# A change to a kernel

A Trainium2 kernel in raw Bass. Each change is traced through the code before it is run; then its result is given, and at the end why.

## The inputs

From the reference program:

~~~python
D_MODEL = 1024
BATCH = 1
SEQ = 256
DEPTH = 1
N_HEADS_A = 8
N_KV_HEADS_A = 2
HEAD_DIM_A = 64
IDX_HEADS = 8
IDX_DIM = 64
TOPK_MAX = 256
Q_BLOCK = 128
CONV_CH = 512
CONV_WIDTH = 31
N_MEM = 256
MEM_HEADS = 4
MEM_HEAD_DIM = 128
N_BRANCHES = 3
N_GROUPS = 4
EXPERTS_PER_GROUP = 8
N_EXPERTS = N_GROUPS * EXPERTS_PER_GROUP
TOP_K_INNER = 2
D_FF_EXPERT = 256
ROPE_THETA = 10000.0
EPS = 1e-6
SPLIT_SIZES = (
    N_HEADS_A * HEAD_DIM_A,
    N_KV_HEADS_A * HEAD_DIM_A,
    N_KV_HEADS_A * HEAD_DIM_A,
    IDX_HEADS * IDX_DIM,
    IDX_DIM,
    IDX_HEADS,
    2 * CONV_CH,
    MEM_HEADS * MEM_HEAD_DIM,
    N_BRANCHES * D_MODEL,
)
IN_COLS = sum(SPLIT_SIZES)
DEPTH_2 = 2
HEAD_DIM = 64
MIX_WIDTH = D_MODEL
ATT_Q_HEADS = (MIX_WIDTH // 2) // HEAD_DIM
ATT_KV_HEADS = 2
ATT_GROUP = ATT_Q_HEADS // ATT_KV_HEADS
ATT_WIDTH = ATT_Q_HEADS * HEAD_DIM
ATT_KV_WIDTH = ATT_KV_HEADS * HEAD_DIM
WINDOW = 128
BLOCK = 128
RWKV_HEADS = (MIX_WIDTH // 4) // HEAD_DIM
N_MOD = 9
def setup_inputs(seed=0):
    out = dict(first_inputs(seed))
    for name, value in second_inputs(seed + 1).items():
        if name != "x":
            out[name + "_2"] = value
    return out
def setup_inputs(seed=0):
    import zlib
    import numpy as np
    out = dict(_drawn_inputs(seed))
    spreads = {}
    factors = {'b_gate': 8.0,
     'ln_b': 4.933,
     'g_mem': 3.443,
     'g_qm': 8.0,
     'g_km': 3.572,
     'b_re': 8.0,
     'att_q_gain_2': 7.604,
     'att_k_gain_2': 7.569,
     'att_sinks_2': 12.271,
     'rwkv_w_w2_2': 8.0,
     'rwkv_a0_2': 3.63,
     'rwkv_a_w2_2': 4.054,
     'rwkv_k_k_2': 2.67,
     'rwkv_gn_w_2': 3.482,
     'rwkv_gn_b_2': 21.868}
    for name, (base, spread) in spreads.items():
        noise = np.random.default_rng([zlib.crc32(name.encode()), seed]).standard_normal(out[name].shape)
        drawn = base * np.exp(spread * noise) if base else spread * noise
        out[name] = __import__('jax').numpy.asarray(drawn.astype(out[name].dtype))
    for name, factor in factors.items():
        out[name] = (out[name] * factor).astype(out[name].dtype)
    return out
~~~

## The kernel

This version passes the check below. Parts that the changes do not touch are left out, as marked.

~~~python
import math
from contextlib import ExitStack
from dataclasses import dataclass
import numpy as np
import concourse.bass as bass
from concourse import mybir
P = 128
D = 1024
KD = D // P
T = 256
NT = T // P
EPS = 1e-6
# ... lines 13 to 19 left out
N_GROUP = 4
PER_GROUP = N_EXP // N_GROUP
TAPS = 31
LAYERS = 2
D_FF = 2816
CHUNK = 64
SLOTS = 6
SLAB = 2048
RING = 7
ADA_BLOCKS = 9 * D // P
KB = 256
# ... lines 31 to 34 left out
    ones = np.ones((P, P), np.float32)
    p = np.arange(P)
    half = (p[:, None] // 64 == p[None, :] // 64).astype(np.float32)
# ... lines 38 to 61 left out
    small = np.zeros((P, 8), np.float32)
# ... lines 63 to 65 left out
    parts = dict(eye=eye, ones=ones, small=small, half=half, rot=rot, dup0=dup0, dup1=dup1, cos=cos,
                 sin=sin, causal0=causal0, causal1=causal1, window1=window1, strict=strict, incl=incl,
                 reset=reset, before=(p[:, None] < p[None, :]).astype(np.float32),
                 iota=np.tile(p.astype(np.float32), (P, 1)), **{f"level{n}": v for n, v in enumerate(levels)})
# ... lines 70 to 73 left out
    return np.ascontiguousarray(np.concatenate(list(parts.values()), axis=1)), where
# ... lines 75 to 80 left out
SEMAPHORES = {
# ... lines 82 to 105 left out
    "uhi_ready": "the high part of half of a unit's up weights", "dhi_ready": "that of its down weights",
    "gt_hi": "a step's turned activations, high part (or whole, for a gathered tile)",
# ... lines 108 to 116 stand in the diff
    "qka_normed": "queries and key, normed", "rl_used": "rectified logits are used", "qa_roped": "queries, rotated",
    "ka_roped": "key, rotated", "dsa_mask": "the mask of selected keys", "qkm_normed": "memory queries and keys, normed",
# ... lines 119 to 154 left out
    for seg, members in enumerate(kinds):
        here, s0 = [], s
# ... lines 157 to 201 left out
def build(nc, a, out, dbg=None):
    F = mybir.dt.float32
# ... lines 204 to 209 left out
    with ctx:
        def sb(name, shape):
            return ctx.enter_context(nc.sbuf_tensor(name, shape, F))
        S = {name: ctx.enter_context(nc.semaphore(name)) for name in SEMAPHORES}
# ... lines 214 to 221 left out
        ada = sb("ada", [P, LAYERS * 72])
# ... lines 223 to 226 left out
        lora_g = sb("lora_g", [P, LAYERS, T])
        modg = sb("modg", [P, LAYERS * 6, KD])
# ... lines 229 to 234 stand in the diff
        rsB = sb("rsB", [P, 512])
        silu_at = nc.sbuf_base
        silu = sb("silu", [P, 2, T])
        gu = sb("gu", [P, 2, T])
# ... lines 239 to 245 stand in the diff
        region = sb("region", [P, region_n])
        bank = [ctx.enter_context(nc.psum_tensor(f"bank{i}", [P, 512], F)) for i in range(8)]
        def C(name, lo=0, hi=None):
            at, w = CW[name]
            return const[:, at + lo:at + (w if hi is None else hi)]
# ... lines 251 to 263 left out
        B1 = layout(0, memh=(8, T), qi=(4, T), ki=(T,), wi=(NT, 8), ka=(T,), kdup=(2, T), va=(NT, P), qa=(4, T),
                    u=(4, 30 + T), ug=(4, T), y=(4, T), qm=(4, T), km=(4, T), vm=(NT, 512),
                    gate=(24, T), oa=(4, T), amask=(NT, T), score=(NT, T), pick=(NT, T),
# ... lines 267 to 273 left out
        def parts_at(name, shape, offset):
            return nc.alloc_sbuf_tensor_at(name, [P, *shape], FR, offset=offset)
        def over(name, view, shape=(SLAB,)):
            return parts_at(name, shape, region_at + 4 * (view.offset - region[:, 0:1].offset))
        slab_low = [parts_at(f"slab_low{n}", [SLAB], slab_at + 4 * SLAB * n) for n in range(SLOTS)]
        def zone(at, n):
            return region[:, at:at + n]
        def split_zone(name, at, shape):
            return parts_at(name, shape, region_at + 4 * at)
        d_raw = [zone(8 * KB * x, SLAB) for x in range(2)]
# ... lines 284 to 289 stand in the diff
        perm = perm_r[:, :, :].bitcast(F)
        elog = zone(27 * KB, NT * N_EXP).rearrange("p (t e) -> p t e", t=NT)
        second = zone(27 * KB + NT * N_EXP, NT * PER_GROUP).rearrange("p (t e) -> p t e", t=NT)
        permT = zone(28 * KB, (N_GROUP - 1) * T).rearrange("p (i t) -> p i t", i=N_GROUP - 1)
# ... lines 294 to 300 stand in the diff
        gT_lo = [parts_at(f"gT_lo{b}", [2, T], silu_at + 4096 * b + 2048) for b in range(2)]
        gT_few = [nc.alloc_sbuf_tensor_at(f"gT_few{b}", [P, 2, P], F, offset=silu_at + 4096 * b)
                  for b in range(2)]
        act_s, gu_s = lnt[:, 0:T], lnt[:, T:2 * T]
        gu_f = [rsB[:, x * T:(x + 1) * T] for x in range(2)]
# ... lines 306 to 316 stand in the diff
        B2["C1T"] = flat_praw[:, 0:1024].rearrange("p (a b) -> p a b", a=2)
        B2["C2T"] = flat_praw[:, 1024:2048].rearrange("p (a b) -> p a b", a=2)
# ... lines 319 to 392 left out
        ring = []
        for_act, for_dve = [], []
        low_used = []
        up_slab = []
        UNITS, SLOTS_OF = plan()
# ... lines 398 to 405 left out
            return sum(1 for x in UNITS[:u + 1] if x.split)
# ... lines 407 to 413 stand in the diff
                [members[0].halves[0] + r + 2] if r > 2 else []
            return [x for x in h if chained or x <= members[-1].halves[1]]
# ... lines 416 to 418 left out
        GROUPS = [(t, h) for t in range(NT) for h in (0, 1, 4, 5)]
        MEM_GROUPS = [(t, h) for t in range(NT) for h in (0, 2)]
# ... lines 421 to 426 left out
        def _(pe):
            w = Seen()
            n_slab = [0]
            def mm(o, lhsT, rhs, start=False):
                return nc.tensor.matmul(o, lhsT, rhs, start=start, stop=True, skip_group_check=True)
            def product(consumer):
                n = len(ring)
                if n >= RING:
                    who, k = ring[n - RING]
                    if who:
                        pe.wait_ge(S["read_by_" + who], k)
                b = n % RING
                ring.append((consumer, sum(r == consumer for r, _ in ring) + 1))
                if consumer:
                    (for_act if consumer == "act" else for_dve).append(b)
                return bank[b]
# ... lines 443 to 447 left out
            def ring_free(b):
                who, k = next((r for n, r in reversed(list(enumerate(ring))) if n % RING == b), (None, 0))
                if who:
                    pe.wait_ge(S["read_by_" + who], k)
# ... lines 452 to 515 left out
            def keep_warm(n):
                ps = product(None)
                for _ in range(n):
                    mm(ps[:, 0:T], C("ones"), const[:, 0:T], True)
            def norm_sum(kc=KD):
                ps = product("act")
                for j in range(kc):
                    if j % 2 == 0:
                        pe.wait_ge(S["sq"], w("sq"))
                    m = mm(ps[:, 0:T], C("ones"), sq[:, j, :], j == 0)
                m.then_inc(S["for_act"], 1)
# ... lines 527 to 577 left out
            def up_mm(unit, t, s, kc):
# ... lines 579 to 582 left out
                hi = w_hi[h % 3][:, :].rearrange("p (k c) -> p k c", k=4)[:, k, :]
                lo = slab_low[up_slab[h][0]][:, :].rearrange("p (k c) -> p k c", k=4)[:, k, :]
                if unit.kind == "few":
                    cols = slice((unit.group - 1) * P, unit.group * P)
                    a_hi, a_lo = hg_hi[:, kc, cols], hg_lo[:, kc, cols]
                else:
                    cols = slice(t * P, (t + 1) * P)
# ... lines 590 to 594 left out
            def ffn_mm(unit, j, s, kc):
                h = unit.halves[j]
                if kc == 0:
                    pe.wait_ge(S["ulo_ready"], h + 1)
                hi = w_hi[h % 3][:, :].rearrange("p (k c) -> p k c", k=KD)[:, kc, :]
                lo = slab_low[up_slab[h][0]][:, :].rearrange("p (k c) -> p k c", k=KD)[:, kc, :]
                for ab in range(2):
                    o, cols = place(s)[:, ab * T:(ab + 1) * T], slice(ab * P, (ab + 1) * P)
                    mm(o, hi[:, cols], h_hi[:, kc, :], kc == 0 and ab == 0)
# ... lines 604 to 609 stand in the diff
                    n_slab[0] += 1
                    up_slab.append((slot, w(f"slab{slot}_in", 16)))
                    slab_end.append(half_used(h))
            def bank_free(s, seg):
# ... lines 614 to 617 left out
                if unit.kind == "ffn":
                    pe.wait_ge(S["gut"], old + 1)
# ... lines 620 to 735 left out
            def ffn(seg):
                quiet()
# ... lines 738 to 760 stand in the diff
                while len(ring) % RING:
                    ring.append((None, 0))
            pe.wait_ge(S["const_in"], w("const_in", 16))
            def to_features(src, sem):
                pe.wait_ge(S[sem], w(sem, 16))
                for kc in range(0, KD, 2):
# ... lines 767 to 770 left out
                    m.then_inc(S["for_act"], 1)
            def to_columns(n):
                ps = product("act")
                transpose(ps[:, 0:ROW_COUNTS[n]], rows[n][0:ROW_COUNTS[n], :]).then_inc(S["for_act"], 1)
# ... lines 775 to 937 left out
            for group in ((0, 1), (2,)):
# ... lines 939 to 942 left out
                m.then_inc(S["for_act"], 1)
# ... lines 944 to 950 left out
            m.then_inc(S["for_dve"], 1)
# ... lines 952 to 962 stand in the diff
                    key_value()
                    short = projection(hT, 4, "act")
# ... lines 965 to 970 left out
                    m.then_inc(S["for_act"], 1)
# ... lines 972 to 1135 left out
                    for b in range(KD):
# ... lines 1137 to 1142 left out
                                   j == 0)
# ... lines 1144 to 1151 stand in the diff
            for t in range(NT):
                for x in range(2):
# ... lines 1154 to 1157 left out
                    m.then_inc(S["for_act"], 1)
        @block.scalar
        def _(act):
# ... lines 1161 to 1164 left out
            def tables(name):
                if table[0] != name:
                    nc.scalar.preload_act_table_set(name)
                    table[0] = name
            LNEXP, SIG, SILU = "natural_log_exp_and_others", "sigmoid_and_others", "silu_and_others"
            def take():
                act.wait_ge(S["for_act"], w("for_act"))
                return bank[next(banks)]
# ... lines 1173 to 1175 left out
            def link(ins):
                ins.then_inc(S["act_step"], 1)
                act.wait_ge(S["act_step"], w("act_step"))
# ... lines 1179 to 1184 left out
            def rsqrt_of(ps_ap, dst, scale, bias, sem=None):
                n = ps_ap.shape[-1]
                if "rs" in w.n:
                    act.wait_ge(S["rs"], w.n["rs"])
                w("rs")
                ins = nc.scalar.activation(lnt[:, 0:n], ps_ap, ACT.Ln, scale=scale, bias=bias)
                read(ins)
                act.wait_ge(S["read_by_act"], w.n["read_by_act"])
                if "rs" in started:
                    act.wait_ge(S["rs_used"], w("rs_used"))
                started.add("rs")
                nc.scalar.activation(dst, lnt[:, 0:n], ACT.Exp, scale=-0.5).then_inc(S[sem], 1)
# ... lines 1197 to 1200 left out
            def norm(glu_next=False, parts=None, shift=None):
                tables(LNEXP)
                for x in range(0, KD, 2):
                    act.wait_ge(S["x_ready"], w("x_ready", 2))
                    nc.scalar.activation(sq[:, x:x + 2, :], xT[:, x:x + 2, :], ACT.Square).then_inc(S["sq"], 1)
                rsqrt_of(take()[:, 0:T], rsB[:, 0:T], 1.0 / D, C("small", 0, 1), "rs")
                if glu_next:
                    split_h(shift=shift)
                else:
                    split_h(parts)
                    split_slab(mix_hi, 2)
# ... lines 1212 to 1255 left out
            def up_high(h):
# ... lines 1257 to 1261 left out
                nc.scalar.activation(w_hi[h % 3][:, :], slab[slot][:, :], ACT.Copy).then_inc(S["uhi_ready"], 1)
            def down_high(unit):
# ... lines 1264 to 1266 left out
                if k >= 0:
                    act.wait_ge(S["down_done"], k + 1)
                nc.scalar.activation(d_hi[x][:, :], d_raw[b], ACT.Copy).then_inc(S["dhi_ready"], 1)
            low_slabs = iter(low_used)
            def split_slab(w_hi, k):
# ... lines 1272 to 1290 stand in the diff
                def turned_high(s):
# ... lines 1292 to 1294 left out
                    if unit.u >= 2:
                        act.wait_ge(S["down_done"], unit.u - 1)
                    src = place(s)[:, 0:T].rearrange("p (a b) -> p a b", a=2)
                    dst = gT_hi[b][:, :, t * P:(t + 1) * P] if unit.split else gT_few[b][:, :, :]
                    nc.scalar.activation(dst, src, ACT.Copy).then_inc(S["gt_hi"], 1)
                def copy_y(i):
                    act.wait_ge(S["down_done"], next(u.u for u in members if u.group == i and u.x == 7) + 1)
                    if i > 1:
                        act.wait_ge(S["scattered"], i - 1)
# ... lines 1304 to 1308 left out
                for unit, t, s, pending in SLOTS_OF[0]:
# ... lines 1310 to 1323 left out
                    if s == 0:
                        act.wait_ge(S["c_in"], 16)
                        nc.scalar.activation(c_act, c_act, ACT.Silu).then_inc(S["c_act"], 1)
                up_high(members[-1].halves[1] + 3)
                copy_y(N_GROUP - 1)
            def ffn(seg, chained):
                tables(SILU)
                members = [u for u in UNITS if u.seg == seg]
                s0, h0 = members[0].steps[0], members[0].halves[0]
                def hidden_high(s):
                    unit = unit_of(s)
                    b, j = unit.u % 2, s - unit.steps[0]
# ... lines 1336 to 1346 stand in the diff
                        up_high(h)
# ... lines 1348 to 1432 left out
            def gate(c):
                evac(B1["gate"][:, c, :], func=ACT.Sigmoid, bias=col("b_gate", c))
# ... lines 1435 to 1478 left out
            for t in range(NT):
                m = nc.scalar.activation(route("e21", t, 1), route("e8", t, 8)[:, 1:2], ACT.Exp,
                                         bias=route("nv1", t, 1))
# ... lines 1482 to 1490 left out
            evac(permT[:, 2, :])
# ... lines 1492 to 1499 stand in the diff
                    split_slab(mix_hi, k)
# ... lines 1501 to 1585 left out
                nc.scalar.activation(sq[:, 0:2, :], V["W"], ACT.Square).then_inc(S["yc_sq"], 1)
                rsqrt_of(take()[:, 0:512], rsB[:, 0:512], 1.0 / 64, C("small", 1, 2), "rs")
                act.wait_ge(S["mix_ready"], l + 1)
# ... lines 1589 to 1595 stand in the diff
                    evac(hT[:, 4 * t + 2 * x:4 * t + 2 * x + 2, :].rearrange("p a b -> p (a b)"), 512)
            act.wait_ge(S["read_by_act"], w.n["read_by_act"])
# ... lines 1598 to 1602 left out
        def _(dve):
# ... lines 1604 to 1606 left out
            def take():
                dve.wait_ge(S["for_dve"], w("for_dve"))
                return bank[next(banks)]
# ... lines 1610 to 1612 left out
            def step(ins):
                ins.then_inc(S["dve_step"], 1)
                w("dve_step")
            def later(k=0):
                dve.wait_ge(S["dve_step"], w.n["dve_step"] - k)
            def link(ins):
                step(ins)
                later()
            def norm(src, gain, dst, sem="hn", bias=None, split=False, hi=h_hi, lo=h_lo):
                dve.wait_ge(S["rs"], w("rs"))
                for j in range(KD + 3):
                    if j < KD:
                        ins = V_.scalar_tensor_tensor(dst[:, j, :], src[:, j, :], gain(j), rsB[:, 0:T],
                                                      ALU.mult, ALU.mult)
                        if bias is None:
                            ins.then_inc(S[sem], 1)
                        else:
                            step(ins)
                    if bias is not None and 1 <= j <= KD:
                        later(1 if j < KD else 0)
                        V_.tensor_scalar(dst[:, j - 1, :], dst[:, j - 1, :], bias(j - 1), None, ALU.add)\
                            .then_inc(S[sem], 1)
                    if j == KD:
                        dve.wait_ge(S[sem], w(sem, KD))
                        dve.sem_inc(S["rs_used"], 1)
                    if split and j >= 3:
                        dve.wait_ge(S["h_high"], w("h_high"))
                        V_.tensor_tensor(lo[:, j - 3, :], hT[:, j - 3, :], hi[:, j - 3, :].bitcast(F),
                                         ALU.subtract).then_inc(S["h_split"], 1)
            def router_low(first, end):
                for j in range(first, end):
# ... lines 1644 to 1661 stand in the diff
                slot = up_slab[h][0]
                dve.wait_ge(S["uhi_ready"], h + 1)
                V_.tensor_tensor(slab_low[slot][:, :], slab[slot][:, :], w_hi[h % 3][:, :].bitcast(F), ALU.subtract)\
                    .then_inc(S["ulo_ready"], 1)
# ... lines 1666 to 1670 left out
            def scale_rs(dst, gain_col, nb):
                dve.wait_ge(S["rs"], w("rs"))
# ... lines 1673 to 1720 left out
            def attend(groups, *args, **kw):
                scaled, probabilities = attention(groups, *args, **kw)
# ... lines 1723 to 1732 left out
            def ada_piece(seg, p):
                l, c0, _, rate = ADA_PLAN[seg]
                o, r = 72 * l + c0 + p, p % (2 * rate)
                part = (ffn_ada if seg else moe_ada)[r]
# ... lines 1737 to 1743 stand in the diff
                    else:
                        dve.wait_ge(S[name], k)
                    if gate is None:
# ... lines 1747 to 1756 stand in the diff
                def hidden(s):
                    unit = unit_of(s)
                    t = s - unit.steps[0]
                    dve.wait_ge(S["silu_ready"], s + 1)
                    if s:
                        dve.wait_ge(S["tr_done"], s)
                    c = route("cfull", t, 8)[:, unit.x:unit.x + 1] if unit.kind == "full" else \
                        cg[:, (unit.group - 1) * 8 + unit.x:(unit.group - 1) * 8 + unit.x + 1]
                    V_.scalar_tensor_tensor(gu_s, act_s, c, place(s)[:, T:2 * T], ALU.mult, ALU.mult)\
                        .then_inc(S["gut"], 1)
                def turned_low(s):
# ... lines 1768 to 1772 left out
                    cols = slice(t * P, (t + 1) * P)
# ... lines 1774 to 1784 left out
                for unit, t, s, pending in SLOTS_OF[0]:
                    use = ada_slot(0, s)
                    if s == 1:
                        dve.wait_ge(S["c_act"], w("c_act"))
# ... lines 1789 to 1798 left out
                    if unit is not None and s == unit.steps[-1]:
                        up_low(unit.halves[1] + 2)
# ... lines 1801 to 1808 stand in the diff
                def hidden(s):
                    dve.wait_ge(S["silu_ready"], s + 1)
# ... lines 1811 to 1816 stand in the diff
                    dve.wait_ge(S["gt_hi"], s + 1)
                    V_.tensor_tensor(gT_lo[b][:, j, :], gu_f[s % 2], gT_hi[b][:, j, :].bitcast(F), ALU.subtract)\
                        .then_inc(S["gt_lo"], 1)
                for unit, j, s, pending in SLOTS_OF[seg]:
                    r = s - s0
# ... lines 1822 to 1828 stand in the diff
                        up_low(h)
# ... lines 1830 to 1838 left out
                        ada_piece(seg, p)
# ... lines 1840 to 1846 stand in the diff
                dve.wait_ge(S["ada_step"], ada_before(1 + 2 * l if 0 in parts else 2 + 2 * l))
                made = slice(at + lo, at + lo + n)
                link(V_.tensor_tensor(ada[:, made], ada[:, made], b_ada[:, made], ALU.add))
                for s in parts:
                    tile, ga, _ = par_at(("g_ffn1_2", "g_mix_2", "g_ffn2_2")[s], l)
                    link(V_.scalar_tensor_tensor(modg[:, l * 6 + s, :],
                                                 ada[:, at + (3 * s + 1) * 8:at + (3 * s + 2) * 8],
                                                 1.0, tile[:, ga:ga + 8], ALU.add, ALU.mult))
                    f = 1.0 if s == 1 else 0.5
# ... lines 1856 to 1861 stand in the diff
            norm(memT, lambda j: col("g_mem", j), B1["memh"], "memh")
# ... lines 1863 to 1948 left out
            both = [(own, g) for g in range(len(GROUPS))] + [(mem, g) for g in range(len(MEM_GROUPS))]
# ... lines 1950 to 1957 left out
                    merge(1 if i <= len(GROUPS) else 0, d)
# ... lines 1959 to 1965 stand in the diff
                        read(V_.tensor_tensor(xT[:, d, :], xT[:, d, :], ps[:, 0:T], ALU.add))
                    else:
# ... lines 1968 to 1973 stand in the diff
                step(V_.memset(route2(nm, n), PAD))
# ... lines 1975 to 2064 left out
            for l in range(LAYERS):
                V = B2
                gain = lambda s, l=l: (lambda j: modg[:, l * 6 + s, j:j + 1])
                shift = lambda s, l=l: (lambda j: ada[:, 72 * l + 3 * s * 8 + j:72 * l + 3 * s * 8 + j + 1])
# ... lines 2069 to 2076 stand in the diff
                for k in range(2, MIX_SLABS):
                    mix_low(l, k)
# ... lines 2079 to 2083 left out
                link(V_.tensor_tensor(V["ysh"], V["praw"][:, :, 0:T], V["praw"][:, :, 1:1 + T], ALU.subtract))
# ... lines 2085 to 2096 left out
                    step(V_.tensor_tensor_scan(V["cs"][:, c, :], C("reset"), V["sw"][:, c, :], 0.0, ALU.mult, ALU.add))
# ... lines 2098 to 2104 left out
                    step(V_.tensor_scalar(V["ysh"][:, 2 + c, :], V["aa"][:, c, :], 1.0, col("rwkv_k_a_2", c, l),
                                          ALU.subtract, ALU.mult))
                later()
                link(V_.scalar_tensor_tensor(k_, V["ysh"][:, 2:4, :], 1.0, k_, ALU.add, ALU.mult))
                for c in range(2):
                    step(V_.scalar_tensor_tensor(V["ysh"][:, c, :], r_[:, c, :], col("rwkv_r_k_2", c, l),
                                                 k_[:, c, :], ALU.mult, ALU.mult))
# ... lines 2112 to 2142 left out
                            link(V_.tensor_tensor(off, V["AT"][:, g, :].rearrange("p (a b) -> p a b", a=4),
                                                  b3(C("level0"), 4), ALU.mult))
                            link(V_.tensor_tensor(TT, b3(C("eye"), 4), off, ALU.subtract))
                            dve.sem_inc(S["tt_ready"], 1)
                            link(V_.tensor_tensor(off, V["AT"][:, g, :].rearrange("p (a b) -> p a b", a=4),
                                                  b3(C("level1"), 4), ALU.mult))
# ... lines 2149 to 2157 left out
                            read(V_.tensor_tensor(V["Tm"][:, g, :], V["Tm"][:, g, :], ps[:, :], ALU.subtract))
                        ps = take()
                        read(V_.tensor_tensor(V["TT"][:, g, :], V["TT"][:, g, :], ps[:, :], ALU.subtract))
                        if lev < 5:
                            link(V_.tensor_tensor(V["off"][:, g, :].rearrange("p (a b) -> p a b", a=4),
                                                  V["AT"][:, g, :].rearrange("p (a b) -> p a b", a=4),
                                                  b3(C(f"level{lev + 1}"), 4), ALU.mult))
# ... lines 2165 to 2207 left out
                dve.wait_ge(S["rs"], w("rs"))
# ... lines 2209 to 2218 left out
                dve.sem_inc(S["mix_ready"], 1)
# ... lines 2220 to 2227 stand in the diff
        @block.sync
        def _(sp):
            w = Seen()
            n_slab = [0]
            def before(n):
                if n >= SLOTS:
                    name, k = slab_end[n - SLOTS]
                    sp.wait_ge(S[name], k)
# ... lines 2236 to 2256 left out
            def stream(members, source, gate_sem=None):
# ... lines 2258 to 2262 left out
                for n, unit in enumerate(members):
                    up_load(unit, source(unit, "up"))
                    if n == 1 and gate_sem:
                        sp.wait_ge(S[gate_sem], w(gate_sem))
# ... lines 2267 to 2270 left out
            def ada_loads(unit):
# ... lines 2272 to 2275 left out
                s0, before_ = first.steps[0], ada_before(unit.seg)
                for r in range(UNITS[unit.u - 1].steps[0] - s0 + 1, unit.steps[0] - s0 + 1):
                    for p in ada_slot(unit.seg, r):
                        if p == 0 and unit.seg == 0:
                            sp.wait_ge(S["tok_ready"], w("tok_ready"))
                        if p == 0 and unit.seg == 1:
                            sp.wait_ge(S["up_done"], s0)
                        if p >= 2 * rate:
                            sp.wait_ge(S["ada_step"], before_ + p - 2 * rate + 1)
                        elif before_:
                            sp.wait_ge(S["ada_step"], before_)
# ... lines 2287 to 2289 left out
                        sp.dma_start((moe_ada if unit.seg == 0 else ffn_ada)[x], src).then_inc(S[f"ada_in{x}"], 16)
            first_c = CW["half"][0]
            sp.dma_start(const[:, 0:first_c], a["const"][:, 0:first_c]).then_inc(S["const_in"], 16)
            sp.dma_start(xin, a["x"][0].rearrange("(t p) d -> p t d", p=P)).then_inc(S["x_in"], 16)
            w_in = a["w_in"][0]
            matrix(w_in, 768, 512)
            sp.dma_start(memin, a["mem"][0].rearrange("(t p) d -> p t d", p=P)).then_inc(S["mem_in"], 16)
# ... lines 2297 to 2384 left out
~~~

## The check

Each version is built for the chip and then run in the instruction-level simulator with its race detector on. The run must end, and the outputs must be finite and agree with the reference within bounds. A version can fail by a data race, a semaphore race, a deadlock, NaN or inf, wrong values, a read of memory that it has not written, or a refusal by the build. The simulator fills memory that was never written with NaN and refuses most reads of bytes that still belong to an earlier tile. The race detector takes semaphore waits and drains, with what follows from them, as order. Queue order serves between TensorE's matmuls and transposes, except in the row-tile case below; on another engine it does not order a compute instruction's write after an earlier compute instruction's read, whatever the distance. It also counts as data races, when nothing orders them, two engines on one PSUM bank and 32-partition quadrant, reads included; two matmuls from different row tiles of one tiling mode into one bank and quadrant; and two Pool instructions in which different Q7 cores both read or both write the same 16 partitions, the cores being counted from each operand's start partition. A wait on an engine's compute instruction covers its earlier compute instructions. Most reads of SBUF or PSUM bytes last written under another tensor's name are refused, padding included.

## Change 1, to the kernel above

~~~diff
--- before.py
+++ after.py
@@ -108,9 +108,12 @@
     "hg_high": "the high part of a chunk of the gathered h", "y_copied": "half of a group's output, on chip",
     "tok_ready": "h by tokens",
     "h_high": "the high part of a chunk of the normalised residual",
+    "raw_high": "the high part of a shift, or of a chunk of the scaled residual", "raw_sq": "two chunks of its squares",
     "ulo_ready": "the low part of half of a unit's up weights", "dlo_ready": "that of its down weights",
     "gt_lo": "a step's turned activations, low part", "hg_low": "a chunk of the gathered h, low part",
     "h_split": "both parts of a chunk of the normalised residual",
+    "raw_split": "both parts of a shift, or of a chunk of the scaled residual", "mod_ready": "a part's gain and shift",
+    "sq_sum": "its squares, added to two chunks", "raw_gate": "the gate half of a step of the scaled residual, normalised",
     "dve_step": "a step of its own chains", "hn": "a chunk of the normalised residual",
     "memh": "a chunk of the normalised memory", "memh_all": "all of it, its source is free",
     "rs_used": "the reciprocal norms are used", "ki_normed": "index key, normed", "idx_roped": "index queries and key",
@@ -229,6 +232,7 @@
         xT = sb("xT", [P, KD, T])
         hT_at = nc.sbuf_base
         hT = sb("hT", [P, KD, T])
+        sb("hT_more", [P, 2 * KD])
         sq_at = nc.sbuf_base
         sq = sb("sq", [P, KD, T])
         lnt = sb("lnt", [P, 512])
@@ -239,7 +243,7 @@
         rows = [silu[:, 0, 0:P]] + [gu[:, n // 2, (n % 2) * P:(n % 2 + 1) * P] for n in range(4)] \
             + [silu[:, 1, 0:P]]
         gT_more = sb("gT_more", [P, 4 * T])
-        tiny = sb("tiny", [P, 192])
+        tiny = sb("tiny", [P, 184])
         ids = ctx.enter_context(nc.sbuf_tensor("ids", [1, 8], mybir.dt.int32))
         region_n = 25616
         region_at = (nc.sbuf_base + 31) // 32 * 32
@@ -284,6 +288,7 @@
         d_low = [split_zone(f"d_low{x}", 8 * KB * x, [SLAB]) for x in range(2)]
         d_hi = [split_zone(f"d_hi{x}", (16 + 8 * x) * KB, [SLAB]) for x in range(2)]
         w_hi = [split_zone(f"w_hi{x}", (32 + 8 * x) * KB, [SLAB]) for x in range(3)]
+        raw_hi, raw_lo = split_zone("raw_hi", 88 * KB, [KD, T + 2]), parts_at("raw_lo", [KD, T + 2], hT_at)
         h_hi, h_lo = split_zone("h_hi", 56 * KB, [KD, T]), split_zone("h_lo", 64 * KB, [KD, T])
         GS = (N_GROUP - 1) * P
         perm_r = split_zone("perm_r", 24 * KB, [NT, GS])
@@ -294,7 +299,7 @@
         hg_hi, hg_lo = split_zone("hg_hi", 72 * KB, [KD, GS]), split_zone("hg_lo", 84 * KB, [KD, GS])
         htok_hi, htok_lo = parts_at("htok_hi", [NT, D], sq_at), split_zone("htok_lo", 16 * KB, [NT, D])
         y_few = sq[:, 4:8, :].rearrange("p a b -> p (a b)")
-        c_act = zone(96 * KB, D)
+        c_act = zone(96 * KB + 2 * KD, D)
         moe_ada = [hT[:, 4 * x:4 * x + 4, :].rearrange("p a b -> p (a b)") for x in range(2)]
         ffn_ada = [zone((72 + 4 * x) * KB, D) for x in range(4)]
         gT_hi = [parts_at(f"gT_hi{b}", [2, T], silu_at + 4096 * b) for b in range(2)]
@@ -306,11 +311,12 @@
         B2 = layout(0, q=(4, T), k=(T,), kdup=(2, T), v=(NT, P), praw=(8, 1 + T),
                     pm=(8, T), W=(2, T), gB=(2, T), sw=(2, T), csp=(2, T), Winv=(2, T), Wprev=(2, T), aa=(2, T),
                     kk=(2, T), al=(2, T), be=(2, T), kap=(2, T), rho=(2, T), bon=(2, T),
-                    ysh=(8, T), AT=(2, 512), BT=(2, 512), Tm=(2, 512), TT=(2, 512), off=(2, 512),
+                    AT=(2, 512), BT=(2, 512), Tm=(2, 512), TT=(2, 512), off=(2, 512),
                     M1=(2, 512), R=(T,), state=(2, P), cb=(2, T), cc=(2, T), ch=(2, T), cu=(2, 2 + T),
-                    cs=(2, T))
+                    cs=(2, T), ysh=(8, T))
+        assert B2["cs"].offset + 2 * T <= region[:, 88 * KB:].offset
         B2["o"], B2["cy"] = B2["q"], B2["ch"]
-        assert B2["cs"].offset + 2 * T <= c_act.offset
+        assert B2["ysh"].offset + KD * T <= c_act.offset
         for n, name in enumerate(("vt", "bt", "kt", "negU")):
             B2[name] = B2["ysh"][:, 2 * n:2 * n + 2, :]
         flat_praw = B2["praw"].rearrange("p a b -> p (a b)")
@@ -407,7 +413,16 @@
         def unit_of(s):
             return next(u for u in UNITS if s in u.steps)
         def place(s):
-            return bank[s % (2 if unit_of(s).seg == 0 else 4)]
+            seg = unit_of(s).seg
+            if seg and s == SLOTS_OF[seg][0][2] + 2:
+                return bank[4]
+            return bank[s % (2 if seg == 0 else 4)]
+        def raw_place(s0, x, ab):
+            return bank[(s0 + ((0, 3), (1, 2))[x][ab]) % 4][:, 0:T + 2]
+        def twice(v):
+            return v.unsqueeze(2).to_broadcast([P, KD, 2])
+        def shift_col(x, ab):
+            return tiny[:, 152 + 2 * x + ab:153 + 2 * x + ab]
         def next_halves(seg, r, chained):
             members = [u for u in UNITS if u.seg == seg]
             h = [members[0].halves[0] + 3, members[0].halves[0] + 4] if r == 2 else \
@@ -604,6 +619,25 @@
                     mm(o, hi[:, cols], h_lo[:, kc, :])
                     m = mm(o, lo[:, cols], h_hi[:, kc, :])
                 return m
+            def raw_mm(unit, x, s0, kc):
+                h = unit.halves[x]
+                if kc == 0:
+                    pe.wait_ge(S["ulo_ready"], h + 1)
+                hi = w_hi[h % 3][:, :].rearrange("p (k c) -> p k c", k=KD)[:, kc, :]
+                lo = slab_low[up_slab[h][0]][:, :].rearrange("p (k c) -> p k c", k=KD)[:, kc, :]
+                for ab in range(2):
+                    o, cols = raw_place(s0, x, ab), slice(ab * P, (ab + 1) * P)
+                    mm(o, hi[:, cols], raw_hi[:, kc, :], kc == 0)
+                    mm(o, hi[:, cols], raw_lo[:, kc, :])
+                    m = mm(o, lo[:, cols], raw_hi[:, kc, :])
+                return m
+            def raw_norm_sum(seg):
+                while len(ring) % RING != 6:
+                    ring.append((None, 0))
+                ps = product("act")
+                pe.wait_ge(S["sq_sum"], seg)
+                mm(ps[:, 0:T], C("ones"), sq[:, 0, :], True)
+                mm(ps[:, 0:T], C("ones"), sq[:, 1, :]).then_inc(S["for_act"], 1)
             def slabs_of(unit):
                 for h in unit.halves:
                     slot = n_slab[0] % SLOTS
@@ -738,23 +772,35 @@
                 members = [u for u in UNITS if u.seg == seg]
                 s0 = members[0].steps[0]
                 w("hn", KD)
-                for unit, j, s, pending in SLOTS_OF[seg][:-1]:
+                slabs_of(members[0])
+                pe.wait_ge(S["raw_split"], w("raw_split"))
+                for kc in range(KD // 2):
+                    pe.wait_ge(S["raw_split"], w("raw_split"))
+                    for x in range(2):
+                        raw_mm(members[0], x, s0, kc)
+                for x in range(2):
+                    for kc in range(KD // 2, KD):
+                        if x == 0:
+                            pe.wait_ge(S["raw_split"], w("raw_split"))
+                        m = raw_mm(members[0], x, s0, kc)
+                    m.then_inc(S["up_done"], 1)
+                    if x == 0:
+                        raw_norm_sum(seg)
+                for unit, j, s, pending in SLOTS_OF[seg][2:-1]:
                     if j == 0:
                         slabs_of(unit)
-                    if s == s0:
-                        for kc in range(KD):
-                            pe.wait_ge(S["h_split"], w("h_split"))
-                            for x in range(2):
-                                m = ffn_mm(unit, x, s + x, kc)
-                                if kc == KD - 1:
-                                    m.then_inc(S["up_done"], 1)
-                    if s <= s0 + 1:
-                        continue
+                    if s == s0 + 3:
+                        pe.wait_ge(S["gut"], s0 + 1)
                     bank_free(s, seg)
                     for kc in range(KD):
+                        if s == s0 + 2:
+                            pe.wait_ge(S["h_split"], w("h_split"))
                         m = ffn_mm(unit, j, s, kc)
                         if kc == KD - 1:
                             m.then_inc(S["up_done"], 1)
+                    if s == s0 + 3:
+                        pe.wait_ge(S["gut"], s0 + 3)
+                        ring_free(6)
                     if j:
                         down(UNITS[unit.u - 1])
                 down(members[-1])
@@ -952,11 +998,11 @@
             moe()
             for l in range(LAYERS):
                 for part in range(2):
-                    norm_sum()
-                    keep_warm(6)
                     if part == 0:
                         ffn(1 + 2 * l)
                         continue
+                    norm_sum()
+                    keep_warm(6)
                     V = B2
                     w("hn", KD)
                     project_split(range(12), mix_hi, m_hi, m_lo, paced=True)
@@ -1144,8 +1190,6 @@
                         m.then_inc(S["for_dve"], 1)
                         if b % 2:
                             used("for_dve")
-                norm_sum()
-                keep_warm(6)
                 ffn(2 + 2 * l)
             for i in range(KD):
                 pe.wait_ge(S["x_ready_pe"], w("x_ready_pe"))
@@ -1272,19 +1316,31 @@
                 slot, there = next(low_slabs)
                 act.wait_ge(S[f"slab{slot}_in"], there)
                 nc.scalar.activation(w_hi[k % 3][:, :], slab[slot][:, :], ACT.Copy).then_inc(S["phi_ready"], 1)
-            def split_h(h_hi=h_hi, shift=None):
+            def split_h(h_hi=h_hi, shift=None, src=hT):
                 for j in range(KD):
                     act.wait_ge(S["hn"], w("hn"))
                     if shift is None:
                         ins = nc.scalar.activation(h_hi[:, j, :], hT[:, j, :], ACT.Copy)
                     else:
-                        ins = nc.scalar.activation(h_hi[:, j, :], hT[:, j, :], ACT.Identity, bias=shift(j))
+                        ins = nc.scalar.activation(h_hi[:, j, :], src[:, j, :], ACT.Identity, bias=shift(j))
                     ins.then_inc(S["h_high"], 1)
             def silu_of(s):
                 act.wait_ge(S["up_done"], s + 1)
                 if s:
                     act.wait_ge(S["gut"], s)
                 nc.scalar.activation(act_s, place(s)[:, 0:T], ACT.Silu).then_inc(S["silu_ready"], 1)
+            def raw_norm(seg, gain, shift):
+                tables(LNEXP)
+                act.wait_ge(S["mod_ready"], seg)
+                nc.scalar.activation(raw_hi[:, :, T:T + 2], twice(shift), ACT.Copy).then_inc(S["raw_high"], 1)
+                for d in range(KD):
+                    act.wait_ge(S["x_ready"], w("x_ready"))
+                    nc.scalar.activation(raw_hi[:, d, 0:T], xT[:, d, :], ACT.Copy, scale=gain[:, d:d + 1])\
+                        .then_inc(S["raw_high"], 1)
+                for x in range(0, KD, 2):
+                    nc.scalar.activation(sq[:, x:x + 2, :], xT[:, x:x + 2, :], ACT.Square).then_inc(S["raw_sq"], 1)
+                rsqrt_of(take()[:, 0:T], rsB[:, T:2 * T], 1.0 / D, C("small", 0, 1), "rs")
+                split_h(shift=lambda j: shift[:, j:j + 1], src=sq)
             def moe():
                 tables(SILU)
                 members = [u for u in UNITS if u.seg == 0]
@@ -1336,11 +1392,14 @@
                     act.wait_ge(S["gut"], s + 1)
                     act.wait_ge(S["down_done"], unit.u - 1)
                     nc.scalar.activation(gT_hi[b][:, j, :], gu_f[s % 2], ACT.Copy).then_inc(S["gt_hi"], 1)
+                def raw_silu(x):
+                    act.wait_ge(S["raw_gate"], w("raw_gate"))
+                    nc.scalar.activation(act_s, act_s, ACT.Silu, bias=shift_col(x, 0)).then_inc(S["silu_ready"], 1)
                 for unit, j, s, pending in SLOTS_OF[seg]:
                     r = s - s0
                     ahead = next_halves(seg, r, chained)
                     for x in pending:
-                        silu_of(x)
+                        raw_silu(x - s0) if x < s0 + 2 else silu_of(x)
                     if unit is None:
                         tables(LNEXP)
                     for h in ahead[:1]:
@@ -1492,8 +1551,7 @@
             moe()
             for l in range(LAYERS):
                 V = B2
-                shift = lambda s, l=l: (lambda j: ada[:, 72 * l + 3 * s * 8 + j:72 * l + 3 * s * 8 + j + 1])
-                norm(glu_next=True, shift=shift(0))
+                raw_norm(1 + 2 * l, modg[:, l * 6, :], ada[:, 72 * l:72 * l + 8])
                 ffn(1 + 2 * l, False)
                 act.wait_ge(S["ada_step"], ada_before(2 + 2 * l))
                 for k in range(2):
@@ -1589,7 +1647,7 @@
                 first = next(u for u in UNITS if u.seg == 2 + 2 * l)
                 for h in range(first.halves[0], first.halves[0] + 3):
                     up_high(h)
-                norm(glu_next=True, shift=shift(2))
+                raw_norm(2 + 2 * l, modg[:, l * 6 + 2, :], ada[:, 72 * l + 48:72 * l + 56])
                 ffn(2 + 2 * l, l < LAYERS - 1)
             for t in range(NT):
                 for x in range(2):
@@ -1644,18 +1702,32 @@
                     dve.wait_ge(S["h_high"], w("h_high"))
                     V_.tensor_tensor(h_lo[:, j, :], hT[:, j, :], h_hi[:, j, :].bitcast(F), ALU.subtract)\
                         .then_inc(S["h_split"], 1)
+            def raw_shift(shift):
+                dve.wait_ge(S["raw_high"], w("raw_high"))
+                V_.tensor_tensor(raw_lo[:, :, T:T + 2], twice(shift), raw_hi[:, :, T:T + 2].bitcast(F),
+                                 ALU.subtract).then_inc(S["raw_split"], 1)
+            def raw_low(d, gain):
+                dve.wait_ge(S["raw_high"], w("raw_high"))
+                V_.scalar_tensor_tensor(raw_lo[:, d, 0:T], xT[:, d, :], gain[:, d:d + 1],
+                                        raw_hi[:, d, 0:T].bitcast(F), ALU.mult, ALU.subtract)\
+                    .then_inc(S["raw_split"], 1)
+            def raw_squares():
+                dve.wait_ge(S["raw_sq"], w("raw_sq", KD // 2))
+                link(V_.tensor_tensor(sq[:, 0:4, :], sq[:, 0:4, :], sq[:, 4:8, :], ALU.add))
+                V_.tensor_tensor(sq[:, 0:2, :], sq[:, 0:2, :], sq[:, 2:4, :], ALU.add).then_inc(S["sq_sum"], 1)
             def norm_dense(gain, shift):
+                rs = rsB[:, T:2 * T]
                 dve.wait_ge(S["rs"], w("rs"))
                 for j in range(KD + 2):
                     if j < KD:
-                        V_.scalar_tensor_tensor(hT[:, j, :], xT[:, j, :], gain(j), rsB[:, 0:T], ALU.mult, ALU.mult)\
+                        V_.scalar_tensor_tensor(sq[:, j, :], xT[:, j, :], gain[:, j:j + 1], rs, ALU.mult, ALU.mult)\
                             .then_inc(S["hn"], 1)
                     if j == KD:
                         dve.wait_ge(S["hn"], w("hn", KD))
                         dve.sem_inc(S["rs_used"], 1)
                     if j >= 2:
                         dve.wait_ge(S["h_high"], w("h_high"))
-                        V_.scalar_tensor_tensor(h_lo[:, j - 2, :], hT[:, j - 2, :], shift(j - 2),
+                        V_.scalar_tensor_tensor(h_lo[:, j - 2, :], sq[:, j - 2, :], shift[:, j - 2:j - 1],
                                                 h_hi[:, j - 2, :].bitcast(F), ALU.add, ALU.subtract)\
                             .then_inc(S["h_split"], 1)
             def up_low(h):
@@ -1737,7 +1809,7 @@
                 dve.wait_ge(S[f"ada_in{r}"], w(f"ada_in{r}", 16))
                 V_.scalar_tensor_tensor(part, part, 1.0, c_act, ALU.mult, ALU.mult, accum_out=ada[:, o:o + 1])\
                     .then_inc(S["ada_step"], 1)
-            def add_output(seg, gate, name, k):
+            def add_output(seg, gate, name, k, gain=None):
                 for x in range(4):
                     if x < 3:
                         dve.wait_ge(S["bank_done"], 3 * seg + x + 1)
@@ -1747,10 +1819,15 @@
                         V_.tensor_tensor(xT[:, 2 * x:2 * x + 2, :], xT[:, 2 * x:2 * x + 2, :],
                                          bank[4 + x][:, :].rearrange("p (a b) -> p a b", a=2), ALU.add)\
                             .then_inc(S["x_ready"], 2)
-                        continue
-                    for d in (2 * x, 2 * x + 1):
+                    for d in (2 * x, 2 * x + 1) if gate is not None else ():
                         V_.scalar_tensor_tensor(xT[:, d, :], bank[4 + x][:, (d % 2) * T:(d % 2 + 1) * T], gate(d),
                                                 xT[:, d, :], ALU.mult, ALU.add).then_inc(S["x_ready"], 1)
+                    if gain is not None and x:
+                        raw_low(2 * x - 2, gain)
+                        raw_low(2 * x - 1, gain)
+                if gain is not None:
+                    raw_low(KD - 2, gain)
+                    raw_low(KD - 1, gain)
                 dve.wait_ge(S["x_ready"], w("x_ready", KD))
             def moe():
                 members = [u for u in UNITS if u.seg == 0]
@@ -1801,8 +1878,11 @@
                     for p in use:
                         ada_piece(0, p)
                 up_low(members[-1].halves[1] + 3)
+                modulation(0, (0,))
+                raw_shift(ada[:, 0:8])
                 copy_y(N_GROUP - 1)
-                add_output(0, None, "scattered", N_GROUP - 1)
+                add_output(0, None, "scattered", N_GROUP - 1, modg[:, 0, :])
+                raw_squares()
             def ffn(seg, gate, chained, mixer=None):
                 members = [u for u in UNITS if u.seg == seg]
                 s0 = members[0].steps[0]
@@ -1811,6 +1891,19 @@
                     if s - 2 >= s0:
                         dve.wait_ge(S["gt_lo"], low_steps(s - 2))
                     V_.tensor_tensor(gu_f[s % 2], act_s, place(s)[:, T:2 * T], ALU.mult).then_inc(S["gut"], 1)
+                def raw_hidden(s):
+                    x, rs = s - s0, rsB[:, T:2 * T]
+                    dve.wait_ge(S["up_done"], s + 1)
+                    if x:
+                        dve.wait_ge(S["gut"], s)
+                    for ab in range(2):
+                        step(V_.tensor_copy(shift_col(x, ab), raw_place(s0, x, ab)[:, T:T + 1]))
+                    later()
+                    V_.tensor_tensor(act_s, raw_place(s0, x, 0)[:, 0:T], rs, ALU.mult).then_inc(S["raw_gate"], 1)
+                    link(V_.tensor_tensor(gu_s, raw_place(s0, x, 1)[:, 0:T], rs, ALU.mult))
+                    dve.wait_ge(S["silu_ready"], s + 1)
+                    V_.scalar_tensor_tensor(gu_f[x], gu_s, shift_col(x, 1), act_s, ALU.add, ALU.mult)\
+                        .then_inc(S["gut"], 1)
                 def hidden_low(s):
                     unit = unit_of(s)
                     b, j = unit.u % 2, s - unit.steps[0]
@@ -1822,7 +1915,7 @@
                     use = ada_slot(seg, r)
                     ahead = next_halves(seg, r, chained)
                     for x in pending:
-                        hidden(x)
+                        raw_hidden(x) if x < s0 + 2 else hidden(x)
                     for p in use[:1]:
                         ada_piece(seg, p)
                     for h in ahead[:1]:
@@ -1840,7 +1933,14 @@
                 if mixer is not None:
                     for k in range(2):
                         mix_low(mixer, k)
-                add_output(seg, gate, "down_done", members[-1].u + 1)
+                l = seg // 2
+                if seg % 2 or l == LAYERS:
+                    add_output(seg, gate, "down_done", members[-1].u + 1)
+                    return
+                modulation(l, (0,))
+                raw_shift(ada[:, 72 * l:72 * l + 8])
+                add_output(seg, gate, "down_done", members[-1].u + 1, modg[:, l * 6, :])
+                raw_squares()
             def modulation(l, parts):
                 at = 72 * l
                 _, lo, n, _ = ADA_PLAN[2 * l + (0 not in parts)]
@@ -1856,6 +1956,7 @@
                     link(V_.tensor_scalar(modg[:, l * 6 + 3 + s, :],
                                           ada[:, at + (3 * s + 2) * 8:at + (3 * s + 3) * 8],
                                           1.0, f, ALU.add, ALU.mult))
+                dve.sem_inc(S["mod_ready"], 1)
             dve.wait_ge(S["params"], w("params"))
             link(V_.memset(B1["u"][:, :, 0:30], 0.0))
             norm(xT, lambda j: col("g_mix", j), hT)
@@ -1959,7 +2060,7 @@
             for d in range(KD):
                 merge(2, d)
             dve.sem_inc(S["merged"], 1)
-            def residual(gate):
+            def residual(gate, gain=None):
                 for d in range(KD):
                     ps = take()
                     if gate is None:
@@ -1968,6 +2069,10 @@
                         read(V_.scalar_tensor_tensor(xT[:, d, :], ps[:, 0:T], gate(d), xT[:, d, :],
                                                      ALU.mult, ALU.add))
                     dve.sem_inc(S["x_ready"], 1)
+                    if gain is not None and d:
+                        raw_low(d - 1, gain)
+                if gain is not None:
+                    raw_low(KD - 1, gain)
                 w("x_ready", KD)
             residual(None)
             for nm, n in (("gpad", 16), ("list1", 8), ("list2", 8)):
@@ -2069,8 +2174,7 @@
                 gate = lambda s, l=l: (lambda j: modg[:, l * 6 + 3 + s, j:j + 1])
                 def flat(nm):
                     return V[nm].rearrange("p a b -> p (a b)")
-                modulation(l, (0,))
-                norm_dense(gain(0), shift(0))
+                norm_dense(modg[:, l * 6, :], ada[:, 72 * l:72 * l + 8])
                 ffn(1 + 2 * l, gate(0), False, l)
                 modulation(l, (1, 2))
                 norm(xT, gain(1), hT, bias=shift(1), split=True, hi=m_hi, lo=m_lo)
@@ -2220,8 +2324,10 @@
                 first = next(u for u in UNITS if u.seg == 2 + 2 * l)
                 for h in range(first.halves[0], first.halves[0] + 3):
                     up_low(h)
-                residual(gate(1))
-                norm_dense(gain(2), shift(2))
+                raw_shift(ada[:, 72 * l + 48:72 * l + 56])
+                residual(gate(1), modg[:, l * 6 + 2, :])
+                raw_squares()
+                norm_dense(modg[:, l * 6 + 2, :], ada[:, 72 * l + 48:72 * l + 56])
                 ffn(2 + 2 * l, gate(2), l < LAYERS - 1)
             for i in range(KD):
                 dve.sem_inc(S["x_ready_pe"], 1)
~~~

### Trace

1. Hunks in order.
 - Six new semaphores: `raw_high`, `raw_sq`, `raw_split`, `mod_ready`, `sq_sum`, `raw_gate`.
 - `hT_more` of 16 columns; `tiny` 192→184.
 - `raw_hi` at 88 KB of `region`, `raw_lo` over `hT`; `c_act` moves up 16.
 - `ysh` goes to the end of B2, with two asserts.
 - `place`, `raw_place` (banks 0-3), `twice`, `shift_col` (`tiny` 152..155).
 - PE: `raw_mm`, `raw_norm_sum` (bank 6), a new `ffn` prologue, `norm_sum`/`keep_warm` dropped before both FFNs.
 - ACT: `split_h(src)`, `raw_norm`, `raw_silu`.
 - DVE: `raw_shift`, `raw_low`, `raw_squares`, `norm_dense` into `sq`, `add_output`/`residual` with a gain, `raw_hidden`, earlier `modulation(l, (0,))`, `mod_ready`.

2. Space. `raw_hi` is 8·258 = 2064 floats from 22528, ending at 24592. `c_act` starts at 24576+16 = 24592 and ends at 25616, exactly `region_n`. `raw_lo` needs 2064 floats; `hT` plus `hT_more` give 2048+16, if adjacent. Both are successive `sb` calls. Net SBUF growth is 64−32 = 32 bytes.

3. B2. Summing the list, `cu` ends at 21516, `cs` at 22028 ≤ 22528, and `ysh` at 24076 ≤ 24592, so both asserts hold. The names from `AT` to `cs` move down 2048. Names laid over them sit on left-out lines; views taken by name move with their tensors.

4. Who owns `raw_hi`'s bytes before the first write? `hg_lo` covers 21504..24576 and is read by PE. ACT writes `raw_hi` after its own `copy_y(N_GROUP - 1)`, which waits `down_done` for the last group's unit, later on PE than those reads. Columns T:T+2 come from the shift copy and 0:T from eight copies, so every byte PE reads is written under `raw_hi`. For segment 2 the bytes held `ysh`; ACT has waited `mix_ready` by then.

5. Who owns `raw_lo`'s bytes? In the MoE they hold `moe_ada`. `modulation(0, (0,))` first waits `ada_step` for all pieces of segment 0, so the DMA writes and DVE accumulates are over before `raw_shift`. At the end of segment 2, `raw_lo` was last read by PE for the first unit, far behind `down_done`.

6. Does `mod_ready` count right? Increments: MoE (1), `modulation(0,(1,2))` (2), the tail of segment 2 with `l = seg // 2 = 1` (3), `modulation(1,(1,2))` (4). ACT waits 1, 2, 3, 4 for segments 1..4. Segment 4 gives l = 2 = `LAYERS` and returns early. The gain and shift slices agree: 72l and 72l+48, modg 6l and 6l+2.

7. Can DVE and ACT deadlock in `add_output`? DVE `raw_shift` waits `raw_high` 1; ACT gives it after `mod_ready`, already raised. Then x=0 raises `x_ready` by two chunks; ACT copies d=0,1; DVE reaches `raw_low(0)`, `raw_low(1)` only at x=1, and 6,7 after the loop. ACT issues all nine `raw_high` before any `take()`, so the PE norm sum is not awaited early. In the MoE, `raw_shift` stands before DVE's `copy_y(3)`; the printed ACT waits ahead of it are `down_done` and `scattered` 2, neither needing that copy. `raw_low` reads `xT` after DVE wrote it: `x_ready`, ACT, `raw_high` order the pair.

8. `sq`. ACT squares only after all eight `x_ready` waits; the last follows `scattered` 3, so PE has finished `y_few`. Four `raw_sq` increments meet `w("raw_sq", KD // 2)`. The first add is linked before the second. PE waits `sq_sum` ≥ seg and sums chunks 0 and 1, which hold all eight. `norm_dense` overwrites `sq` after `rs`, which follows that matmul through `take()`.

9. PE counts. `raw_split` is waited 1+4+4 = 9 times against 1+8 increments. Each raw bank has one group with `start` at kc==0 only, and 258 columns fit in 512. `up_done` rises twice, x=0 first. Per the Trainium skill's PSUM page, two engines must not be on the same bank and quadrant at once: DVE reads x=0 from banks s0 and s0+3 while PE finishes x=1 in s0+1 and s0+2.

10. Are banks 0-3 free when raw matmuls begin? After an FFN, `raw_low(0)` follows `add_output`'s `bank_done` wait and ACT's final copies, so older reads are behind. In segment 2 the first `raw_split` arrives while `residual` still reads ring banks; `quiet()` stands ahead, its body left out. On the printed lines this is not shown broken.

11. Bank 6: `raw_norm_sum` pads the ring to index 6 and waits `sq_sum`, after DVE's last output read. Before the first `down`, `ring_free(6)` waits ACT's read.

12. Bank 4: `place(s0+2)` is bank 4, also a down accumulator. After the s0+3 matmuls PE waits `gut` ≥ s0+3, so `hidden(s0+2)` and the silu before it are done. Can this hang? `up_done` for s0+3 is raised first; the half wanted at r=4, h0+6, needs only that step. The pending silu and `hidden` work is issued before `up_high` and `up_low`. The pending lists are left out.

13. Reuse of raw banks: s0+3 takes bank s0+3, the x=0 up half, after `gut` s0+1. Steps s0+4, s0+5 and s0+6 take s0, s0+1 and s0+2; the usual distance-four wait would give `gut` s0+1, s0+2 and s0+3, each after its raw reader.

14. `raw_hidden`. The shift columns are copied, then `later()` before `raw_gate`, so ACT's bias is ready. `gu_s` is linked. For x=1 the destination `gu_f[1]` is `rs` itself; both readers of `rs` have completed (link, and `raw_gate` through `silu_ready`). `norm_dense`'s reads ended at its `hn` wait. Before x=1 rewrites `act_s`, DVE waits `gut` for x=0.

15. Values: the matmul gives W·(gain·x) and, in column T, W·shift. Scaling by rs and adding the column is the normalised projection; `(gu_s + shift)·silu` matches. Columns 152..155 fit `tiny`'s 184; other users are left out.

16. Operands: ACT Copy with a per-partition scale is the engine's `func(scale·in+bias)`; `scalar_tensor_tensor` on DVE reads at most one PSUM tensor. Pool is not involved.

17. No fault is met. The riskiest access is the s0+2 product in bank 4 before `down`, closed by `pe.wait_ge(S["gut"], s0 + 3)`; the remaining doubt is `quiet` and the hidden overlays. The forecast is a pass.

Verdict before the run: it passes the check (chance of passing: 75 in 100).

### Result

The version failed with a data race.

~~~text
RaceCondition: Single-core race (core 0)
WRITE(region) without proper synchronization with prior op READ(region) which is PE instruction #4854, but this WRITE is only synchronized with PE instructions through #4847. The current op is SDMA packets on HWDGE queue of SP (qSPDynamicHW) engines 0,1,2,3,4,5,6,7,8,9,10,11,12,13,14,15 (#267 on engine 0).
Prior Instruction I-5755 :  PE Matmult out=[dt.float32@bank6_set:[[512, 128], [1, 256]]] in=[dt.float32@region_set+20488:[[25616, 128], [1, 256]], dt.float32@slab4_set+1536:[[2048, 128], [1, 128]]] start_tensor_calc=False stop_tensor_calc=True tile_size=(128, 128) tile_position=(0, 0) 
Current Instruction I-19187 :  SP DMACopy wait:S[ada_step]>=72 out=[dt.float32@region_set+20480:[[25616, 128], [1, 1024]]] in=[dt.float32@in_w_ada_2_set+9699328:[[1024, 128], [1, 1024]]] queue=qSPDynamicHW mode=Copy oob_is_err=True cce_op=AluOpType.bypass single_packet=False ant_dge_precooked=True  update:S[ada_in2]+=16
~~~

## Trying a fix

The message names two accesses to `region`. The SP DMA writes 1024 columns from 20480, which is `ffn_ada[2]`; PE #4854 reads 256 columns from 20488. Summing the changed B2, `cc` ends at 20488, so this is `ch`, alias `cy`; the product is likely the mixer's output projection. The DMA's printed wait, `ada_step` 72, counts the pieces of segments 0 and 1 and does not cover that product; its PE order ends at #4847. Before the change `ch` began at 22536, beyond the ada buffers (18432 to 22528). Moving `ysh` last lowered it by 2048. A repair by placement must put `ch` outside these buffers, `w_hi` and `raw_hi`. An SP wait for `residual` ahead of segment 2's up loads risks deadlock, as DVE first needs three new halves. Placing `ch` between `pm` and `W` keeps the end of B2.

~~~diff
--- before.py
+++ after.py
@@ -310,8 +310,9 @@
         gu_f = [rsB[:, x * T:(x + 1) * T] for x in range(2)]
         B2 = layout(0, q=(4, T), k=(T,), kdup=(2, T), v=(NT, P), praw=(8, 1 + T),
-                    pm=(8, T), W=(2, T), gB=(2, T), sw=(2, T), csp=(2, T), Winv=(2, T), Wprev=(2, T), aa=(2, T),
+                    pm=(8, T), ch=(2, T),
+                    W=(2, T), gB=(2, T), sw=(2, T), csp=(2, T), Winv=(2, T), Wprev=(2, T), aa=(2, T),
                     kk=(2, T), al=(2, T), be=(2, T), kap=(2, T), rho=(2, T), bon=(2, T),
                     AT=(2, 512), BT=(2, 512), Tm=(2, 512), TT=(2, 512), off=(2, 512),
-                    M1=(2, 512), R=(T,), state=(2, P), cb=(2, T), cc=(2, T), ch=(2, T), cu=(2, 2 + T),
+                    M1=(2, 512), R=(T,), state=(2, P), cb=(2, T), cc=(2, T), cu=(2, 2 + T),
                     cs=(2, T), ysh=(8, T))
         assert B2["cs"].offset + 2 * T <= region[:, 88 * KB:].offset
~~~

`ch` takes 6152 to 6664, below `w_hi` and the ada buffers, next to `W`, which moves to 6664. The names from `W` to `cc` rise by 512; `cu`, `cs` and `ysh` stay, so both asserts hold. The ada buffers then cover `M1` to `cs`, where `cu` and `cs` should be dead before the output projection. The main risk is an overlay on a left-out line that meets the early write of `ch` or spans the insertion. A pass is more likely than not. Chance of passing: 69 in 100.

The patched version failed with a data race.

~~~text
RaceCondition: Single-core race (core 0)
WRITE(region) without proper synchronization with prior op READ(region) which is PE instruction #4860, but this WRITE is only synchronized with PE instructions through #4847. The current op is SDMA packets on HWDGE queue of SP (qSPDynamicHW) engines 0,1,2,3,4,5,6,7,8,9,10,11,12,13,14,15 (#268 on engine 0).
Prior Instruction I-5762 :  PE Matmult out=[dt.float32@bank0_set:[[512, 128], [1, 256]]] in=[dt.float32@region_set+21516:[[25616, 128], [1, 256]], dt.float32@slab4_set+1152:[[2048, 128], [1, 128]]] start_tensor_calc=False stop_tensor_calc=True tile_size=(128, 128) tile_position=(0, 0) 
[cut]
~~~

### A second try, on top of the first

The run shows the first cause was right and its patch fell short. The race at 20488 is gone, and the next DMA, #268, meets the same hazard. PE #4860 reads 256 columns from 21516. In the patched B2 `cu` starts at 21000 and takes 516, so 21516 is the start of `cs`. Its weights sit at column 1152 of `slab4`, which fits chunk 4 of the product whose chunk 6 read `ch` at column 1536. The message is cut before its DMA; `ffn_ada[3]` at 21504 is the likely target. Before the change `cs` lay beyond 22528; moving `ysh` last lowered it too. So `cs` is also live through that product and must leave the buffers. Placing it after `ch` supplies this, and the assert should then bound `cu`.

~~~diff
--- before.py
+++ after.py
@@ -310,11 +310,11 @@
         gu_f = [rsB[:, x * T:(x + 1) * T] for x in range(2)]
         B2 = layout(0, q=(4, T), k=(T,), kdup=(2, T), v=(NT, P), praw=(8, 1 + T),
-                    pm=(8, T), ch=(2, T),
+                    pm=(8, T), ch=(2, T), cs=(2, T),
                     W=(2, T), gB=(2, T), sw=(2, T), csp=(2, T), Winv=(2, T), Wprev=(2, T), aa=(2, T),
                     kk=(2, T), al=(2, T), be=(2, T), kap=(2, T), rho=(2, T), bon=(2, T),
                     AT=(2, 512), BT=(2, 512), Tm=(2, 512), TT=(2, 512), off=(2, 512),
                     M1=(2, 512), R=(T,), state=(2, P), cb=(2, T), cc=(2, T), cu=(2, 2 + T),
-                    cs=(2, T), ysh=(8, T))
-        assert B2["cs"].offset + 2 * T <= region[:, 88 * KB:].offset
+                    ysh=(8, T))
+        assert B2["cu"].offset + 2 * (2 + T) <= region[:, 88 * KB:].offset
         B2["o"], B2["cy"] = B2["q"], B2["ch"]
         assert B2["ysh"].offset + KD * T <= c_act.offset
~~~

`cs` takes 6664 to 7176, below `w_hi`. The names from `W` to `cu` rise by 512 more; `cu` ends at 22028, where `ysh` still starts, so the asserts hold. The ada buffers then cover only `off`, `M1`, `R`, `state`, `cb`, `cc` and `cu`. `gB` reaches eight columns into `w_hi[0]`, presumably after its last use. Overlays on left-out lines and the second layer remain the doubt, but a pass is more likely than not. Chance of passing: 72 in 100.

The patched version passed the check.

With `ch` and `cs` below the ada buffers the check reports no race; the patched version was not run on a chip. This cures the fault by placement, adds no wait and gives up no part of the change. The first try's "`cu` and `cs` should be dead" was a guess at left-out lines, false for `cs`. Both lists of what the ada buffers cover were too short: `ysh` starts at 22028, so its first 500 columns lie under `ffn_ada[3]` in both patches, and the first patch also left the last eight columns of `off` under `ffn_ada[0]`. The last uses of `ysh` before that load, and of `gB` before `w_hi[0]` is written, stand on left-out lines; only the passing run speaks for them. A wait in `ada_loads` is the other place to mend.

## Why change 1 failed

The rule that decides the case is the race detector's: a DMA write must be ordered after the earlier PE reads of its bytes by semaphore waits or drains, with what follows from them. Before the change placement alone protected both tensors: `ch` cleared the buffers by 8 floats, and `cs` lay at 23564. On a chip the load could overwrite live operands, since the Trainium skill's overview says engines synchronize only through semaphores; not run.

The trace in hindsight. Step 3 failed. It found that `cu` ends at 21516 and `cs` at 22028, and that names from `AT` to `cs` "move down 2048", then checked only the two asserts and closed with "views taken by name move with their tensors". It never set the new ranges against the zones at fixed offsets. Its sentence "Names laid over them sit on left-out lines" passed over the printed `ffn_ada`, which does not move. The 22028 it wrote down for `cs` already lay below the buffers' end. `ada_loads` prints the gate too: segments 0 and 1 have an extra wait for `p == 0`, segment 2 has none.

Steps 4 and 5 asked who owns the bytes of `raw_hi` and `raw_lo` but did not ask it for the moved names. Step 17 put its doubt on "hidden overlays", though this overlay was printed, and named bank 4 as the riskiest access; no message reports a fault there. Its "No fault is met" and its forecast of a pass were wrong. The offsets in steps 2 and 3 and the `mod_ready` counts in step 6 hold.

To carry over. When a change reorders a packed layout, recompute the old and new range of every shifted tensor against the fixed-address zones in the same memory. For each new overlap, find what orders the zone's next write, by a DMA or an engine, after the tensor's last use, and the tensor's first write after the zone's last use.
